# A change to a kernel

A Trainium2 kernel in raw Bass. Each change is traced through the code before it is run; then its result is given, and at the end why.

## The inputs

From the reference program:

~~~python
D_MODEL = 1024
BATCH = 1
SEQ = 256
DEPTH = 2
A_HEADS = 4
A_DK = 64
A_DV = 64
B_HEADS = 8
B_GROUPS = 2
B_HPG = B_HEADS // B_GROUPS
B_DH = 64
C_HEADS = 4
C_DH = 64
MIX_WIDTH = A_HEADS * A_DV + B_HEADS * B_DH + C_HEADS * C_DH
D_FF = 4 * D_MODEL
ROPE_THETA = 500000.0
ROT_DIM = B_DH // 4
EPS = 1e-6
NEG_BIG = -1e30
POS_BIG = 1e30
TINY = 1e-30
HGRN_CHUNK = 64
CMP_BLOCK = 32
CMP_STRIDE = 16
CMP_HIDDEN = 128
SEL_BLOCK = 64
SEL_TOPK = 16
WINDOW = 512
NSA_QBLOCK = 64
FOX_QBLOCK = 128
IN_SPLIT = (
    A_HEADS * A_DK, A_HEADS * A_DK, A_HEADS * A_DV, A_HEADS * A_DV,
    B_HEADS * B_DH,
    B_GROUPS * B_DH, B_GROUPS * B_DH,
    B_GROUPS * B_DH, B_GROUPS * B_DH,
    B_GROUPS * B_DH, B_GROUPS * B_DH,
    3 * B_HEADS,
    C_HEADS * C_DH, C_HEADS * C_DH, C_HEADS * C_DH, C_HEADS,
)
IN_WIDTH = sum(IN_SPLIT)
CTX_LEN = 256
GRID_W = 64
HALF = 0.5
D_FF_2 = 2816
N_ADA = 9
CONV_CH = 384
CONV_K = 31
N_HEADS = 8
Q_LORA = 384
KV_LORA = 256
QK_NOPE = 64
def setup_inputs(seed=0):
    out = dict(first_inputs(seed))
    for name, value in second_inputs(seed + 1).items():
        if name != "x":
            out[name + "_2"] = value
    return out
def setup_inputs(seed=0):
    import zlib
    import numpy as np
    out = dict(_drawn_inputs(seed))
    spreads = {}
    factors = {'norm1_g': 2.701,
     'hgrn_lb_logits': 4.128,
     'hgrn_onorm_g': 7.458,
     'nsa_qn_g': 8.0,
     'nsa_kn_g': 8.0,
     'nsa_cmp_pos': 8.0,
     'fox_qn_g': 8.0,
     'fox_kn_g': 8.0,
     'fox_fb': 54.104,
     'ctx_2': 8.0,
     'c_ctx_2': 3.484,
     'b_ada_2': 5.036,
     'g_ffn1_2': 8.0,
     'g_mix_2': 8.0,
     'b_dw_2': 63.257,
     'ln_g_conv_2': 64.0,
     'ln_b_conv_2': 64.0,
     'b_pw_conv_2': 50.68,
     'g_qnorm_2': 8.0,
     'w_uq_2': 4.855,
     'g_kvnorm_2': 8.0,
     'b_fourier_2': 57.067,
     'b_bgate_2': 41.358,
     'g_ffn2_2': 8.0,
     'g_final_2': 7.745}
    for name, (base, spread) in spreads.items():
        noise = np.random.default_rng([zlib.crc32(name.encode()), seed]).standard_normal(out[name].shape)
        drawn = base * np.exp(spread * noise) if base else spread * noise
        out[name] = jnp.asarray(drawn.astype(out[name].dtype))
    for name, factor in factors.items():
        out[name] = (out[name] * factor).astype(out[name].dtype)
    return out
~~~

## The kernel

This version passes the check below. Parts that the changes do not touch are left out, as marked.

~~~python
from contextlib import ExitStack
import numpy as np
import concourse.bass as bass
from concourse import mybir
F32 = mybir.dt.float32
U32 = mybir.dt.uint32
F32R = mybir.dt.float32r
ALU = mybir.AluOpType
ACT = mybir.ActivationFunctionType
AX_X = mybir.AxisListType.X
P = 128
D = 1024
KT = D // P
T = 256
TT = T // P
DEPTH = 2
EPS = 1e-6
NEG_BIG = -1e30
TINY = 1e-30
DH = 64
LN_SPLIT = 2.0 ** 60
LOG_EXP = "natural_log_exp_and_others"
N_CMP = 15
# ... lines 24 to 32 left out
QH = 8
# ... lines 34 to 38 left out
COL_GROUP = 32
COL_GROUPS = 4
class Product:
    def __init__(self, chunk, group, n, tiles, split, split0):
        self.chunk, self.group, self.n, self.tiles, self.cpg = chunk, group, n, tiles, len(tiles)
        self.split, self.split0 = split, split0
class Segment:
    def __init__(self, pattern, chunk, times, at):
        self.pattern, self.chunk, self.times, self.at = pattern, chunk, times, at
class Group:
# ... lines 49 to 57 stand in the diff
    plan, chunk, group, split0 = {}, 0, 0, 0
    order = []
    for l in range(DEPTH):
        order += [("in_t", l, 18, (8,), (0,)), ("in_a", l, 7, (8,), ()), ("cmp", l, 2, (8,) * 4, ()),
# ... lines 62 to 80 left out
def segments():
    out, seen, pos = [], {}, 0
    for lin in PLAN.values():
# ... lines 84 to 87 left out
        else:
            out.append(Segment(pattern, pos, times, dict(seen)))
        for w in pattern:
            seen[w] = seen.get(w, 0) + times
        pos += times * len(pattern)
    return out, seen
# ... lines 94 to 101 stand in the diff
    at, out = 0, {}
    for name, n in items:
        out[name] = (at, n)
# ... lines 105 to 114 left out
def shape_constants():
# ... lines 116 to 137 left out
    def rope(pos):
        ang = (pos.astype(np.float32)[None, :] * inv[:, None]).astype(np.float32)
        cs, sn = np.ones((P, len(pos))), np.zeros((P, len(pos)))
        for b in (0, 8, DH, DH + 8):
            cs[b:b + 8], sn[b:b + 8] = np.cos(ang), np.sin(ang)
        return cs, sn
    c["cos"], c["sin"] = rope(np.arange(T))
    cc, cs = rope(np.arange(N_CMP) * 16 + 31)
# ... lines 146 to 156 stand in the diff
    lv = np.zeros((P, 8, P))
    for n, L in enumerate(HG_LEVELS + (64,)):
        s, t = i[:, None], i[None, :]
        lv[:, n] = (s // (2 * L) == t // (2 * L)) & (s // L % 2 == 0) & (t // L % 2 == 1)
    lv[:, 7] = eye
    c["lvl"] = lv
# ... lines 163 to 183 left out
        for name, (at, n) in at_of.items():
# ... lines 185 to 189 left out
def pack_params(a):
    rows = {}
    def rep(v):
        return np.tile(v.reshape(1, -1), (P, 1))
    lb = a["hgrn_lb_logits"]
# ... lines 195 to 218 left out
        for name, (at, n) in at_of.items():
# ... lines 220 to 248 left out
        for lo, hi in ((256, 512), (0, 256), (1792, 1920), (2048, 2176), (1024, 1536), (2328, 2840),
                       (1536, 1792), (768, 1024)):
            halves(tiles(w[:, lo:hi]), 8)
        halves(tiles(np.concatenate([w[:, 2304:2328], w[:, 3096:3100]], 1)), 8)
        for lo, hi in ((512, 768), (1920, 2048), (2176, 2304), (2840, 3096)):
# ... lines 254 to 284 left out
        gate = tiles(a["w_bgate_2"][l])
# ... lines 286 to 308 left out
        self.qkn = sem("qkn")
# ... lines 310 to 312 left out
        self.lb = sem("lb")
        self.fa = sem("fa")
# ... lines 315 to 331 left out
        self.cmp_raw = sem("cmp_raw")
# ... lines 333 to 338 left out
        self.vc_done = sem("vc_done")
        self.att_s = sem("att_s")
        self.att_m = sem("att_m")
        self.att_e = sem("att_e")
        self.att_p = sem("att_p")
        self.att_t = sem("att_t")
        self.att_c = sem("att_c")
        self.att_v = sem("att_v")
        self.att_o = sem("att_o")
# ... lines 348 to 389 left out
def kernel_program(nc, streams, consts, params, x_cm, ctx_cm, out_cm, blocks=(1, 2)):
    with ExitStack() as stack:
# ... lines 392 to 417 left out
        small = sb("small", [P, 404])
        hid2 = hid[:, :].rearrange("p (m t) -> p m t", t=2 * T)
        sq = work[:, 4096:8192].rearrange("p (m t) -> p m t", t=2 * T)
        bank = [stack.enter_context(nc.psum_tensor(f"bank{b}", [P, 512], F32)) for b in range(8)]
        def carve(buffer, sizes):
            at, out = 0, []
            for n in sizes:
                out.append(buffer[:, at:at + n])
                at += n
            return out
        def const(k, name, **dims):
            at, n = CONST_SETS[k][0][name]
            v = (con0 if k == 0 else con12)[:, at:at + n]
            return v
        def param(name):
            k = 2 if "@@" in name else 1 if "@" in name else 0
            at, n = PARAM_SETS[k][0][name]
            return (par12 if k else par0)[:, at:at + n]
        limit = sum(x.n * x.cpg for x in PLAN.values()) if 2 in blocks else PLAN["ffn1", 0].chunk
        ident, ones_d = const(0, "ident"), const(0, "ones_d")
        blk64, rot = const(1, "blk64"), const(1, "rot")
# ... lines 439 to 445 stand in the diff
        gtk = const(1, "gtk").rearrange("p (t k) -> p t k", t=TT)
        lvl_u = const(1, "lvl").bitcast(U32).rearrange("p (n t) -> p n t", n=8)
        dft_c = const(2, "dft_c")
        dft_t = const(2, "dft_t").rearrange("p (t c k) -> p t c k", t=TT, c=2)
        HT = 2 * T
        proj_b, qkn_b, sq_b, sc_b, sc2_b = carve(hid, [18 * T, 10 * T, 10 * T, 4 * T, 2 * T])
        proj = proj_b.rearrange("p (m t) -> p m t", t=T)
        qkn = qkn_b.rearrange("p (m t) -> p m t", t=T)
# ... lines 454 to 456 left out
        qr = sqh[:, 0:4, :]
        kd = sq_b[:, 4 * T:8 * T].rearrange("p (g s t) -> p g s t", g=2, s=2)
        (sm_b, pr_b, pt_b, rstd, lnb, fa_b, gg, ee, qk, q8, vtok_b, sg, kc, sga, mix_b, ada_row) = carve(
            work, [1024, 1024, 1024, 512, 512, 2048, 512, 512, 512, 512, 1792, 512, 512, 512, 2048, 512])
        sm = sm_b.rearrange("p (u k) -> p u k", u=2)
        pr = pr_b.rearrange("p (u k) -> p u k", u=2)
        pt = pt_b.rearrange("p (u k) -> p u k", u=2)
        vtok = vtok_b.rearrange("p (t c) -> p t c", t=TT)
        bc_b = work[:, 0:2 * CMP_L * 2 * N_CMP]
# ... lines 466 to 475 stand in the diff
        q2 = hid[:, 10 * HT:18 * HT].rearrange("p (h t) -> p h t", t=HT)
        cvo = hid[:, 18 * HT:21 * HT].rearrange("p (m t) -> p m t", t=HT)
        att = z[:, 0:4, :]
        four = z[:, 6:10, :]
        (sm2_b, pr2_b, pt2_b, rstd2, lnb2, k2_b, v2_b, f1_b) = carve(
# ... lines 481 to 491 left out
        drained = [sem(f"drained{p}") for p in range(2)]
        s = Semaphores(sem)
        def turns(eng, lin, tail=0):
            per = period(lin.cpg)
            first = per if lin.chunk < SLOTS else 0
            end = (lin.n - tail) // per
            if end - first // per < 2:
                for m in range(lin.n):
                    yield Group(m, m, 0, per)
                return
            for m in range(first):
                yield Group(m, m, 0, per)
            with eng.Fori(first // per, end) as i:
                for j in range(per):
                    yield Group(i * per + j, j, i, per)
            for m in range(end * per, lin.n):
                yield Group(m, m, 0, per)
# ... lines 509 to 553 left out
        def splits_ahead(split, eng, lin, g, following=None):
# ... lines 555 to 562 left out
        def split_product(pe, lin, g, c, dst, wait_part, x_hi, x_lo, start=True, stop=True, order=None):
# ... lines 564 to 584 left out
        def parity(lin, g):
            return (lin.group + g.at) % 2
# ... lines 587 to 606 left out
        def ada_pe(pe, l, step):
            lin = PLAN["ada", l]
            for m in range(2 * step, min(2 * step + 2, lin.n)):
                g, q, c = Group(m, m, 0, lin.n), m // 4, m % 4
                if c == 0 and ADA_QUADS * l + q >= 2:
                    pe.wait_ge(s.ada_out, ADA_QUADS * l + q - 1)
                wait_weights(pe, lin, g, 0)
                for i in range(2):
                    k = 2 * c + i
                    rows = slice(k % COL_GROUPS * COL_GROUP, (k % COL_GROUPS + 1) * COL_GROUP)
                    mm = pe.matmul(ada_bank(l, q)[rows, :], cs[:, k, :],
                                   ring[:, slot_of(lin, g, 0), i * 4 * P:(i + 1) * 4 * P],
                                   start=(k < COL_GROUPS), stop=(k >= COL_GROUPS))
                mm.then_inc(used[slot_of(lin, g, 0)], 1)
            q = (step - 3) // 2
            if step % 2 == 1 and 0 <= q < ADA_QUADS:
                pe.wait_ge(s.ada_row, ADA_QUADS * l + q + 1)
                for j in range(4):
                    mm = pe.matmul(ada_bank(l, q)[:, 2 * j:2 * j + 2], ada_row[:, j * P:(j + 1) * P], fold,
                                   start=True, stop=True)
                mm.then_inc(s.ada_t, 1)
        def ada_act(act, l, step):
            q = (step - 2) // 2
            if step % 2 == 0 and 0 <= q < ADA_QUADS:
                lin = PLAN["ada", l]
                wait_products(act, lin, Group(4 * q + 3, 4 * q + 3, 0, lin.n))
                if ADA_QUADS * l + q >= 1:
                    act.wait_ge(s.ada_t, ADA_QUADS * l + q)
                act.activation(ada_row, ada_bank(l, q)[:, :], ACT.Copy).then_inc(s.ada_row, 1)
        def ada_dve(dve, l, step):
            q = (step - 4) // 2
            if step % 2 == 0 and 0 <= q < ADA_QUADS:
                dve.wait_ge(s.ada_t, ADA_QUADS * l + q + 1)
                c0 = 72 * l + 4 * q
                dve.tensor_tensor(mods[:, l, 8 * q:8 * q + 8].rearrange("p (m c) -> p m c", c=2),
                                  ada_bank(l, q)[:, 0:8].rearrange("p (m c) -> p m c", c=2),
                                  param("bada")[:, c0:c0 + 4].unsqueeze(2).broadcast_to([P, 4, 2]),
                                  ALU.add).then_inc(s.ada_out, 1)
        SHIFT, SCALE, GATE = (0, 3, 6), (1, 4, 7), (2, 5, 8)
# ... lines 646 to 652 left out
        def norm_act(act, n):
# ... lines 654 to 658 left out
            act.activation(rstd[:, 0:w], lnb[:, 0:w], ACT.Exp, scale=-0.5).then_inc(s.rstd, 1)
            if n < 2 * DEPTH:
                for k in range(KT):
                    act.wait_ge(s.norm_value, KT * n + k + 1)
                    act.activation(hn_hi[:, k, 0:w], sq[:, k, 0:w], ACT.Copy).then_inc(s.norm_hi, 1)
            elif is_split(n):
                l, which = divmod(n - 2 * DEPTH, 3)
                for k in range(KT):
                    act.wait_ge(s.norm_value, KT * n + k + 1)
                    for c in range(w // T):
                        t = slice(c * T, (c + 1) * T)
                        last = act.activation(hn_hi[:, k, t], sq[:, k, t], ACT.Identity,
                                              bias=modulation(l)[:, SHIFT[which], k, c:c + 1])
# ... lines 672 to 676 left out
        def norm_low(dve, n, k):
# ... lines 678 to 680 left out
            for c in range(w // T):
                t = slice(c * T, (c + 1) * T)
                last = dve.scalar_tensor_tensor(out=hn_lo[:, k, t], in0=sq[:, k, t],
# ... lines 684 to 855 stand in the diff
            return u, bank[4 + 2 * (u % 2)], bank[5 + 2 * (u % 2)]
        def hg_decayed(l, n):
            return l * (HG_STEPS - 1) + (n if n < NL + 1 else n - 1)
        def hg_pe(pe, l):
            for n in range(HG_STEPS):
# ... lines 861 to 866 left out
                for hh, b in enumerate((b0, b1)):
                    rows = slice(hh * DH, hh * DH + DH)
                    for kt in range(2):
                        for tt in range(1 if far else TT):
                            k0 = kt * T + tt * P
                            keys = (kc if diag else qk)[rows, k0:k0 + P]
                            q0 = k0 + P if far else k0
                            queries = (q8 if diag else qk)[rows, q0:q0 + P]
                            c0 = kt * P if far else (kt * 2 + tt) * P
# ... lines 876 to 880 left out
            for kt in range(2):
                for hh in range(2):
                    rows, c0 = slice(hh * DH, hh * DH + DH), 128 + (2 * kt + hh) * DH
                    for tt in range(TT):
                        dst = bank[4][rows, kt * T + tt * P:kt * T + (tt + 1) * P]
# ... lines 886 to 914 left out
            dve.tensor_tensor_scan(gg, const(1, "reset"), sg, 0.0, ALU.mult, ALU.add)
# ... lines 916 to 1029 left out
        def block1_pe(pe, l):
# ... lines 1031 to 1052 left out
            pe.wait_ge(s.qkn, l + 1)
# ... lines 1054 to 1062 left out
            for g in turns(pe, lin):
                wait_banks(pe, lin, g)
                pe.wait_ge(s.blocks, 2 * l + g.m + 1)
                for c in range(4):
                    wait_weights(pe, lin, g, c)
                    for i in range(8):
                        mm = pe.matmul(bank[2 * parity(lin, g)][:, 0:2 * N_CMP],
                                       ring[:, slot_of(lin, g, c), i * P:(i + 1) * P],
                                       bc_b[:, (g.m * CMP_L + 8 * c + i) * 2 * N_CMP:(g.m * CMP_L + 8 * c + i + 1) * 2 * N_CMP],
                                       start=(c == 0 and i == 0), stop=(c == 3 and i == 7))
                    mm.then_inc(used[slot_of(lin, g, c)], 1)
            pe.wait_ge(s.rope, 4 * l + 4)
# ... lines 1075 to 1088 stand in the diff
            attention_pe(pe, l, units_block1(l))
            pe.wait_ge(s.att_o, N_OUTS1 // DEPTH * (l + 1))
            hg_pe(pe, l)
            lin = PLAN["wo", l]
            for g in turns(pe, lin):
# ... lines 1094 to 1107 left out
        def block1_act(act, l):
# ... lines 1109 to 1111 left out
            if l == 0:
                act.wait_ge(s.lb, 1)
                act.activation(lb, lb, ACT.Exp).then_inc(s.lb, 1)
            lin = PLAN["in_t", l]
            for g, prev in turns_behind(act, lin):
                if g is not None:
                    splits_ahead(split_high, act, lin, g)
                if prev is not None:
                    wait_products(act, lin, prev)
                    act.activation(proj[:, prev.m, :], bank[2 * parity(lin, prev)][:, 0:T],
                                   ACT.Copy).then_inc(drained[parity(lin, prev)], 1)
            lin = PLAN["in_a", l]
            for g in turns(act, lin, tail=2):
                wait_products(act, lin, g)
                act.activation(vtok[:, :, g.m * P:(g.m + 1) * P],
                               bank[2 * parity(lin, g)][:, 0:T].rearrange("p (t c) -> p t c", t=TT),
                               ACT.Copy).then_inc(drained[parity(lin, g)], 1)
            act.drain()
            act.activation(sq_b, proj_b[:, 4 * T:14 * T], ACT.Square).then_inc(s.hn_sq, 1)
            for u in range(5):
                act.wait_ge(s.hn_ms, 5 * l + u + 1)
                act.activation(sq_b[:, u * 2 * T:(u + 1) * 2 * T], bank[4 + u % 2][:, :], ACT.Ln,
                               bias=eps_col).then_inc(s.hn_ln, 1)
            act.drain()
            act.activation(sq_b, sq_b, ACT.Exp, scale=-0.5).then_inc(s.hn_rs, 1)
            act.wait_ge(s.fox_in, l + 1)
            act.activation(lx, lx, ACT.Exp, scale=-1.0)
            act.drain()
            act.activation(ly, lx, ACT.Ln, bias=one_col).then_inc(s.fox_e, 1)
            act.activation(sg, proj_b[:, 0:2 * T], ACT.Sigmoid)
            act.activation(kc, proj_b[:, 0:2 * T], ACT.Sigmoid, scale=-1.0)
# ... lines 1143 to 1152 stand in the diff
            act.wait_ge(s.kc_ms, l + 1)
# ... lines 1154 to 1159 stand in the diff
            for g in turns(act, lin, tail=2):
                splits_ahead(split_high, act, lin, g, PLAN["up", l])
            norm_act(act, 2 * l + 1)
            lin = PLAN["up", l]
            for g, prev in turns_behind(act, lin):
                if g is not None:
                    splits_ahead(split_high, act, lin, g, PLAN["down", l])
                if prev is not None:
                    wait_products(act, lin, prev)
                    q = parity(lin, prev)
                    act.activation(tmp2[:, q, 0:T], bank[2 * q][:, 0:T], ACT.Relu).then_inc(drained[q], 1)
# ... lines 1171 to 1181 left out
        def norm1_dve(dve, n, gain):
# ... lines 1183 to 1186 left out
            for k in range(KT):
                dve.wait_ge(s.norm_hi, KT * n + k + 1)
                dve.tensor_tensor(hn_lo[:, k, 0:T], sq[:, k, 0:T], hn_hi[:, k, 0:T].bitcast(F32),
                                  ALU.subtract).then_inc(s.split_normed, 1)
# ... lines 1191 to 1194 left out
        def add_to_residual(dve, lin, following, context=False):
# ... lines 1196 to 1202 left out
            for g in turns(dve, lin, tail=2):
                split_following(dve, lin, g, following)
                wait_products(dve, lin, g)
                dve.tensor_tensor(res[:, g.m, 0:T], bank[2 * parity(lin, g)][:, 0:T], res[:, g.m, 0:T],
                                  ALU.add).then_inc(drained[parity(lin, g)], 1)
# ... lines 1208 to 1214 left out
        def bounds_dve(dve):
# ... lines 1216 to 1219 left out
            dve.tensor_tensor(lb[:, 2:4], b, lb_u[:, 0:2], ALU.subtract).then_inc(s.lb, 1)
# ... lines 1221 to 1235 left out
        def block1_dve(dve, l):
# ... lines 1237 to 1251 left out
            dve.tensor_tensor(lx, lx, ly, ALU.max).then_inc(s.fox_in, 1)
# ... lines 1253 to 1260 left out
            last.then_inc(s.qkn, 1)
# ... lines 1262 to 1266 left out
            for u in range(2):
# ... lines 1268 to 1271 left out
                dve.tensor_tensor(qr[:, 2 * u:2 * u + 2, :], qr[:, 2 * u:2 * u + 2, :], tmp,
                                  ALU.add).then_inc(s.rope, 1)
                dve.drain()
            for g in range(2):
# ... lines 1276 to 1279 left out
                dve.tensor_tensor(kd[:, g, :, :], kd[:, g, :, :], tmp, ALU.add).then_inc(s.rope, 1)
# ... lines 1281 to 1284 left out
            for st in range(TT):
                for h in range(4):
                    last = dve.tensor_scalar(fa[:, st, h, :], tri[:, st, :], lf[:, 4 * st + h:4 * st + h + 1], None,
                                             ALU.mult)
            last.then_inc(s.fa, 1)
            dve.wait_ge(s.kc_rs, l + 1)
            dve.scalar_tensor_tensor(out=kcn, in0=bank[4][:, 0:2 * N_CMP], scalar=param(f"kng@{l}"), in1=kcb,
# ... lines 1292 to 1304 stand in the diff
            norm1_dve(dve, 2 * l + 1, param(f"norm2@{l}"))
            lin = PLAN["up", l]
            for g, prev in turns_behind(dve, lin):
                if g is not None:
                    splits_ahead(split_low, dve, lin, g, PLAN["down", l])
                if prev is not None:
# ... lines 1311 to 1314 left out
                    dve.tensor_tensor(up_lo[:, prev.m, :], tmp3[:, q, 0:T], up_hi[:, prev.m, :].bitcast(F32),
                                      ALU.subtract).then_inc(s.up_lo, 1)
# ... lines 1317 to 1320 left out
        def block1_pool(pool, l):
# ... lines 1322 to 1332 left out
            for w in range(2):
                for g in range(2):
                    rows = slice(g * DH, g * DH + DH)
                    for h in range(2):
                        src = proj[rows, 14 + w, 16 * h:16 * h + 16 * N_CMP].rearrange("p (n l) -> p l n", l=16)
                        add = pos[rows, w, 16 * h:16 * h + 16].unsqueeze(2).broadcast_to([DH, 16, N_CMP])
# ... lines 1339 to 1346 left out
        def units_block2(l):
            out = [Unit("lat", tt, h=h) for tt in range(TT) for h in range(QH)]
            if seqs(l) == 2:
# ... lines 1350 to 1357 stand in the diff
            return out
        def latent_scores(pe, x):
            pe.wait_ge(s.att_e, x.u - 1)
            for j in range(x.heads):
                mm = pe.matmul(scores(x)[:, j * x.keys:(j + 1) * x.keys],
                               q2[0:QK, x.h + j, x.tt * P:(x.tt + 1) * P],
                               k2[0:QK, x.h + j, x.key0:x.key0 + x.keys], start=True, stop=True)
            mm.then_inc(s.att_s, 1)
        def latent_turn(pe, x):
            pe.wait_ge(s.att_p, x.u + 1)
            pe.wait_ge(s.att_c, x.u)
# ... lines 1369 to 1371 left out
        def latent_values(pe, x):
            pe.wait_ge(s.att_c, x.u + 1)
            pe.wait_ge(s.att_o, x.o - 1 if x.heads == 1 else x.o)
            kt = 4 // x.heads
            for j in range(x.heads):
                h = x.h + j
                rows = slice((h % 2) * DH, (h % 2) * DH + DH)
# ... lines 1379 to 1382 left out
            mm.then_inc(s.att_v, 1)
        def latent_max(dve, x):
            dve.wait_ge(s.att_s, x.u + 1)
            dve.wait_ge(s.att_e, x.u - 1)
# ... lines 1387 to 1390 left out
            dve.tensor_scalar(negmx[:, at:at + x.heads], mx[:, at:at + x.heads], -ATTN_SCALE, None,
                              ALU.mult).then_inc(s.att_m, 1)
        def latent_norm(dve, x):
            dve.wait_ge(s.att_e, x.u + 1)
# ... lines 1395 to 1401 left out
            last.then_inc(s.att_p, 1)
        def latent_exp(act, x):
            act.wait_ge(s.att_m, x.u + 1)
            act.wait_ge(s.att_t, x.u - 1)
            at = 2 * (x.u % 2)
            for j in range(x.heads):
                c = slice(j * x.keys, (j + 1) * x.keys)
                last = act.activation(pr[:, x.u % 2, c], scores(x)[:, c], ACT.Exp, scale=ATTN_SCALE,
                                      bias=negmx[:, at + j:at + j + 1], accum_out=smu[:, at + j:at + j + 1])
# ... lines 1411 to 1420 stand in the diff
        def gated_norm_dve(dve, l, which):
            n = 2 * DEPTH + 3 * l + which
            w = norm_width(n)
# ... lines 1424 to 1432 left out
        def gated_add(dve, l, lin, which, w, following, w_next):
# ... lines 1434 to 1437 left out
            for g in turns(dve, lin, tail=2):
# ... lines 1439 to 1445 left out
                last.then_inc(drained[parity(lin, g)], 1)
# ... lines 1447 to 1543 left out
        BRANCHES = (("mrg_conv", 3, 0), ("mrg_four", 4, 16), ("mrg_mla", 4, 8))
# ... lines 1545 to 1956 left out
        return nc.dram_tensor(name, v.shape, _mybir.dt.from_np(v.dtype), kind="ExternalInput").ap()
# ... lines 1958 to 1966 left out
~~~

## The check

Each version is built for the chip and then run in the instruction-level simulator with its race detector on. The run must end, and the outputs must be finite and agree with the reference within bounds. A version can fail by a data race, a semaphore race, a deadlock, NaN or inf, wrong values, a read of memory that it has not written, or a refusal by the build. The simulator fills memory that was never written with NaN and refuses most reads of bytes that still belong to an earlier tile.

## Change 1, to the kernel above

~~~diff
--- before.py
+++ after.py
@@ -49,9 +49,9 @@
     def __init__(self, m, at, i, per):
         self.m, self.at, self.i, self.per = m, at, i, per
 class Unit:
-    def __init__(self, kind, tt, h=0, g=0, hh=0, tile0=0, first=True, last=True):
-        self.kind, self.tt, self.h, self.g, self.hh, self.tile0 = kind, tt, h, g, hh, tile0
-        self.first, self.last, self.lo = first, last, hh * DH
+    def __init__(self, kind, tt, h=0, g=0, j=0, first=False, last=False):
+        self.kind, self.tt, self.h, self.g, self.j = kind, tt, h, g, j
+        self.first, self.last = first, last
 SLOTS = 4
 SLOT_TILES = 8
 def stream_plan():
@@ -94,8 +94,8 @@
 SEGMENTS, WIDTHS = segments()
 CONST_ALL = [("ident", P), ("ones_d", P), ("fold", 2)]
 CONST_1 = [("blk64", P), ("rot", P), ("dup", 2 * P), ("rotdup", 2 * P), ("cos", T), ("sin", T),
-           ("ccos", 2 * N_CMP), ("csin", 2 * N_CMP), ("causal", TT * T), ("cmask", TT * 2 * N_CMP),
-           ("cneg", TT * 2 * N_CMP), ("tri", TT * T), ("gtk", TT * T), ("reset", 2 * T), ("lvl", 8 * P)]
+           ("ccos", 2 * N_CMP), ("csin", 2 * N_CMP), ("causal", P), ("cmask", TT * N_CMP),
+           ("cneg", TT * N_CMP), ("own", QH), ("tri", TT * T), ("gtk", TT * T), ("reset", 2 * T), ("lvl", 8 * P)]
 CONST_2 = [("ones_ct", P), ("ones_kv", P), ("rot96", P), ("dft_c", 2 * P), ("dft_t", TT * 2 * T), ("mcos", T),
            ("msin", T)]
 def columns(items):
@@ -146,11 +146,12 @@
     c["ccos"], c["csin"] = np.tile(cc, (1, 2)), np.tile(cs, (1, 2))
     q = np.arange(T).reshape(TT, P)
     k = np.arange(T)
-    c["causal"] = np.where(k[None, None] <= q.T[:, :, None], 0.0, NEG_BIG)
+    c["causal"] = np.where(i[None, :] <= i[:, None], 0.0, NEG_BIG)
     end = np.arange(N_CMP) * 16 + 31
     seen = (end[None, None] <= q.T[:, :, None])
-    c["cmask"] = np.tile(seen[:, :, None, :], (1, 1, 2, 1)).astype(float)
-    c["cneg"] = np.where(np.tile(seen[:, :, None, :], (1, 1, 2, 1)), 0.0, NEG_BIG)
+    c["cmask"] = seen.astype(float)
+    c["cneg"] = np.where(seen, 0.0, NEG_BIG)
+    c["own"] = (i[:, None] // N_CMP == np.arange(QH)[None, :]).astype(float)
     c["tri"] = (q.T[:, :, None] <= k[None, None]).astype(float)
     c["gtk"] = (q.T[:, :, None] > k[None, None]).astype(float)
     c["reset"] = np.tile((np.arange(2 * T) % HG_CHUNK != 0).astype(float), (P, 1))
@@ -439,7 +440,7 @@
         dup = const(1, "dup").rearrange("p (g m) -> p g m", g=2)
         rotdup = const(1, "rotdup").rearrange("p (g m) -> p g m", g=2)
         cos, sin = const(1, "cos"), const(1, "sin")
-        causal = const(1, "causal").rearrange("p (t k) -> p t k", t=TT)
+        causal = const(1, "causal")
         cmask = const(1, "cmask").rearrange("p (t k) -> p t k", t=TT)
         cneg = const(1, "cneg").rearrange("p (t k) -> p t k", t=TT)
         tri = const(1, "tri").rearrange("p (t k) -> p t k", t=TT)
@@ -466,10 +467,15 @@
         bc = bc_b.rearrange("p (w l g n) -> p w l g n", w=2, l=CMP_L, g=2)
         fa = fa_b.rearrange("p (s h q) -> p s h q", s=TT, h=4)
         mixt = mix_b.rearrange("p (m t) -> p m t", t=T)
-        (mx, negmx, smu, rcp, lb, lb_t, lb_u, gate_b, lf, lx, ly, lz, qkg, hk, hv, kcn, kcb, krot, vc_b, eps_col,
-         one_col) = carve(small, [4, 4, 4, 4, 4, 4, 4, 48, 8, 8, 8, 8, 10, 30, 30, 30, 30, 30, 128, 1, 1])
+        (mx, negmx, smu, rcp, lb, lb_t, lb_u, gate_b, lf, lx, ly, lz, qkg, hk, hv, kcn, kcb, krot, c_max, c_sum, c_rcp,
+         eps_col, one_col) = carve(small, [4, 4, 4, 4, 4, 4, 4, 48, 8, 8, 8, 8, 10, 30, QH * N_CMP, 30, 30, 30, QH, QH,
+                                           QH, 1, 1])
         gate = gate_b.rearrange("p (t c) -> p t c", t=TT)
-        vc = vc_b.rearrange("p (g d) -> p g d", g=2)
+        heads_n = QH * N_CMP
+        own_b, c_sm, c_pt_b = carve(sm_b, [QH * DH, P, TT * P])
+        own_v = own_b.rearrange("p (h d) -> p h d", h=QH)
+        c_pt = c_pt_b.rearrange("p (t q) -> p t q", t=TT)
+        hv_heads = hv.rearrange("p (g r n) -> p g r n", g=2, n=N_CMP)
         tmp2 = sm_b.rearrange("p (u t) -> p u t", u=2)
         tmp3 = pr_b.rearrange("p (u t) -> p u t", u=2)
         z = hid[:, 0:10 * HT].rearrange("p (m t) -> p m t", t=HT)
@@ -684,172 +690,203 @@
                                                 scalar=modulation(l)[:, SHIFT[which], k, c:c + 1],
                                                 in1=hn_hi[:, k, t].bitcast(F32), op0=ALU.add, op1=ALU.subtract)
             last.then_inc(s.split_normed, 1)
+        EARLY = 6
         def units_block1(l):
             out = []
             for tt in range(TT):
+                out.append(Unit("cmp", tt))
                 for g in range(2):
-                    for hh in range(2):
-                        tile0 = 2 * g
-                        for kind in ("cmp", "slc", "win"):
-                            out.append(Unit(kind, tt, g=g, hh=hh, tile0=tile0,
-                                                       first=kind == "cmp", last=kind == "win"))
-                for hh in range(2):
-                    out.append(Unit("fox", tt, hh=hh))
+                    for j in range(2):
+                        out.append(Unit("slc", tt, g=g, j=j, first=True))
+                        out.append(Unit("win", tt, g=g, j=j, last=True))
+                for j in range(2):
+                    out.append(Unit("fox", tt, j=j, first=True, last=True))
             base, obase = l * len(out), l * sum(x.last for x in out)
-            o = 0
+            vbase = l * sum(x.kind != "cmp" for x in out)
+            o = v = 0
             for n, x in enumerate(out):
-                x.u, x.o, x.l = base + n, obase + o, l
-                x.keys = N_CMP if x.kind == "cmp" else T
+                x.u, x.o, x.v = base + n, obase + o, vbase + v
+                x.kt = 1 if x.kind == "cmp" else x.tt + 1
+                x.keys = N_CMP if x.kind == "cmp" else x.kt * P
+                x.scale = 1.0 if x.kind == "fox" else DH ** -0.5
                 o += x.last
+                v += x.kind != "cmp"
             return out
         N_UNITS1 = DEPTH * len(units_block1(0))
         N_OUTS1 = DEPTH * sum(x.last for x in units_block1(0))
+        N_VALUES1 = DEPTH * sum(x.kind != "cmp" for x in units_block1(0))
         def scores(x):
             return bank[4 + x.u % 2]
-        def head_cols(x):
-            return slice(x.lo, x.lo + DH)
+        def half_scores(x, hh):
+            return bank[4 + hh][:, x.u % 2 * T:(x.u % 2 + 1) * T]
         def unit_scores(pe, x):
             if x.u >= 2:
-                pe.wait_ge(s.att_m, x.u - 1)
-            q0 = x.tt * P
-            rows = slice(x.lo, x.lo + DH)
-            for j in range(2):
-                dst = scores(x)[:, j * x.keys:(j + 1) * x.keys]
+                pe.wait_ge(s.att_e, x.u - 1)
+            q = slice(x.tt * P, (x.tt + 1) * P)
+            if x.kind == "cmp":
+                for h in range(QH):
+                    rows = slice(h % 2 * DH, h % 2 * DH + DH)
+                    mm = pe.matmul(half_scores(x, h % 2)[:, h // 2 * N_CMP:(h // 2 + 1) * N_CMP], qr[rows, h // 2, q],
+                                   kcb[rows, h // 4 * N_CMP:(h // 4 + 1) * N_CMP], start=True, stop=True)
+                mm.then_inc(s.att_s, 1)
+                return
+            for hh in range(2):
+                rows = slice(hh * DH, hh * DH + DH)
+                dst = half_scores(x, hh)[:, 0:x.keys]
                 if x.kind == "fox":
-                    mm = pe.matmul(dst, qkn[rows, 6 + j, q0:q0 + P], qkn[rows, 8 + j, :], start=True, stop=False)
-                    for st in range(TT):
-                        mm = pe.matmul(dst, fa[:, st, 2 * j + x.hh, q0:q0 + P], gtk[:, st, :],
-                                       start=False, stop=(st == TT - 1))
+                    pe.matmul(dst, qkn[rows, 6 + x.j, q], qkn[rows, 8 + x.j, 0:x.keys], start=True, stop=False)
                 else:
-                    key = kcb[rows, x.g * N_CMP:(x.g + 1) * N_CMP] if x.kind == "cmp" else \
-                        kd[rows, x.g, 0 if x.kind == "slc" else 1, :]
-                    mm = pe.matmul(dst, qr[rows, x.tile0 + j, q0:q0 + P], key, start=True, stop=True)
+                    key = kd[rows, x.g, 0 if x.kind == "slc" else 1, 0:x.keys]
+                    pe.matmul(dst, qr[rows, 2 * x.g + x.j, q], key, start=True, stop=False)
+            for hh in range(2):
+                dst = half_scores(x, hh)[:, 0:x.keys]
+                if x.kind == "fox":
+                    for st in range(x.kt):
+                        pe.matmul(dst, fa[:, st, 2 * x.j + hh, q], gtk[:, st, 0:x.keys], start=False, stop=False)
+                mm = pe.matmul(dst[:, x.keys - P:x.keys], ident, causal, start=False, stop=True)
             mm.then_inc(s.att_s, 1)
         def unit_turn(pe, x):
             pe.wait_ge(s.att_p, x.u + 1)
             if x.u >= 1:
                 pe.wait_ge(s.att_c, x.u)
-            kt = 1 if x.kind == "cmp" else TT
-            kw = min(x.keys, P)
-            for j in range(2):
-                for k in range(kt):
-                    mm = pe.transpose(bank[6][0:kw, (j * kt + k) * P:(j * kt + k + 1) * P],
-                                      pr[:, x.u % 2, j * x.keys + k * P:j * x.keys + k * P + kw], ident)
+            if x.kind == "cmp":
+                mm = pe.transpose(bank[6][0:heads_n, 0:P], pr[:, x.u % 2, 0:heads_n], ident)
+            else:
+                for c in range(2 * x.kt):
+                    mm = pe.transpose(bank[6][:, c * P:(c + 1) * P], pr[:, x.u % 2, c * P:(c + 1) * P], ident)
             mm.then_inc(s.att_t, 1)
         VCOL = {"slc": 384, "win": 512, "fox": 640}
+        def out_cols(x):
+            return slice(x.o % 2 * P, x.o % 2 * P + P)
         def unit_values(pe, x):
+            if x.kind == "cmp":
+                return
             pe.wait_ge(s.att_c, x.u + 1)
             if x.first and x.o >= 2:
                 pe.wait_ge(s.att_o, x.o - 1)
-            kt = 1 if x.kind == "cmp" else TT
-            for j in range(2):
-                dst = bank[7][head_cols(x), j * P:(j + 1) * P]
-                for k in range(kt):
-                    if x.kind == "cmp":
-                        v, p_t = vc[0:N_CMP, x.g, :], pt[0:N_CMP, x.u % 2, j * P:(j + 1) * P]
-                    else:
-                        head = 2 * j + x.hh if x.kind == "fox" else x.g
-                        c0 = VCOL[x.kind] + head * DH
-                        v, p_t = vtok[:, k, c0:c0 + DH], pt[:, x.u % 2, (j * kt + k) * P:(j * kt + k + 1) * P]
-                    mm = pe.matmul(dst, v, p_t, start=(x.first and j == 0 and k == 0),
-                                   stop=(x.last and k == kt - 1), skip_group_check=True)
+            if x.kind == "slc":
+                h = 4 * x.g + 2 * x.j
+                pe.matmul(bank[7][:, out_cols(x)], own_b[0:heads_n, h * DH:(h + 2) * DH], c_pt[0:heads_n, x.tt, :],
+                          start=True, stop=False, skip_group_check=True)
+            for k in range(x.kt):
+                for hh in range(2):
+                    head = 2 * x.j + hh if x.kind == "fox" else x.g
+                    c0 = VCOL[x.kind] + head * DH
+                    mm = pe.matmul(bank[7][hh * DH:(hh + 1) * DH, out_cols(x)], vtok[:, k, c0:c0 + DH],
+                                   pt[:, x.v % 2, (hh * x.kt + k) * P:(hh * x.kt + k + 1) * P],
+                                   start=(x.kind == "fox" and k == 0), stop=(x.last and k == x.kt - 1),
+                                   skip_group_check=True)
             mm.then_inc(s.att_v, 1)
         def attention_pe(pe, l, units):
+            unit_scores(pe, units[0])
             for n in range(len(units) + 2):
-                ada_pe(pe, l, n)
-                if n < len(units):
-                    unit_scores(pe, units[n])
+                if n + 1 < len(units):
+                    unit_scores(pe, units[n + 1])
+                ada_pe(pe, l, EARLY + n)
                 if 1 <= n <= len(units):
                     unit_turn(pe, units[n - 1])
                 if n >= 2:
                     unit_values(pe, units[n - 2])
-        def unit_mask(dve, x):
+        def unit_max(dve, x):
             dve.wait_ge(s.att_s, x.u + 1)
             if x.u >= 2:
                 dve.wait_ge(s.att_e, x.u - 1)
-            n = 2 * x.keys
-            src = scores(x)[:, 0:n].rearrange("p (j k) -> p j k", j=2)
-            dst = sm[:, x.u % 2, 0:n].rearrange("p (j k) -> p j k", j=2)
             if x.kind == "cmp":
-                add = cneg[:, x.tt, :].rearrange("p (j k) -> p j k", j=2)
-            else:
-                add = causal[:, x.tt, :].unsqueeze(1).broadcast_to([P, 2, T])
-            dve.scalar_tensor_tensor(out=dst, in0=src, scalar=1.0 if x.kind == "fox" else DH ** -0.5, in1=add,
-                                     op0=ALU.mult, op1=ALU.add)
-            dve.drain()
-            dve.tensor_reduce(mx[:, 2 * (x.u % 2):2 * (x.u % 2) + 2], dst, AX_X, ALU.max)
-            dve.drain()
-            dve.tensor_scalar(negmx[:, 2 * (x.u % 2):2 * (x.u % 2) + 2], mx[:, 2 * (x.u % 2):2 * (x.u % 2) + 2],
-                              -1.0, None, ALU.mult).then_inc(s.att_m, 1)
+                dst = c_sm[:, 0:heads_n].rearrange("p (h k) -> p h k", h=QH)
+                pairs_of = c_sm[:, 0:heads_n].rearrange("p (m hh k) -> p m hh k", hh=2, k=N_CMP)
+                for hh in range(2):
+                    src = half_scores(x, hh)[:, 0:heads_n // 2].rearrange("p (m k) -> p m k", m=QH // 2)
+                    dve.scalar_tensor_tensor(out=pairs_of[:, :, hh, :], in0=src, scalar=x.scale,
+                                             in1=cneg[:, x.tt, :].unsqueeze(1).broadcast_to([P, QH // 2, N_CMP]),
+                                             op0=ALU.mult, op1=ALU.add)
+                dve.drain()
+                dve.tensor_reduce(c_max, dst, AX_X, ALU.max)
+                dve.drain()
+                dve.tensor_tensor(dst, dst, c_max.unsqueeze(2).broadcast_to([P, QH, N_CMP]),
+                                  ALU.subtract).then_inc(s.att_m, 1)
+                return
+            at = 2 * (x.u % 2)
+            for hh in range(2):
+                dve.tensor_reduce(mx[:, at + hh:at + hh + 1], half_scores(x, hh)[:, 0:x.keys], AX_X, ALU.max)
+            dve.drain()
+            dve.tensor_scalar(negmx[:, at:at + 2], mx[:, at:at + 2], -x.scale, None, ALU.mult).then_inc(s.att_m, 1)
         def unit_norm(dve, x):
             dve.wait_ge(s.att_e, x.u + 1)
             at = 2 * (x.u % 2)
-            n = 2 * x.keys
-            p_u = pr[:, x.u % 2, 0:n].rearrange("p (j k) -> p j k", j=2)
             if x.kind == "cmp":
-                dve.tensor_tensor(p_u, p_u, cmask[:, x.tt, :].rearrange("p (j k) -> p j k", j=2), ALU.mult)
+                p_u = pr[:, x.u % 2, 0:heads_n].rearrange("p (h k) -> p h k", h=QH)
+                dve.tensor_tensor(p_u, p_u, cmask[:, x.tt, :].unsqueeze(1).broadcast_to([P, QH, N_CMP]), ALU.mult)
                 dve.drain()
-                dve.tensor_reduce(smu[:, at:at + 2], p_u, AX_X, ALU.add)
+                dve.tensor_reduce(c_sum, p_u, AX_X, ALU.add)
                 dve.drain()
-            dve.tensor_scalar(smu[:, at:at + 2], smu[:, at:at + 2], TINY, None, ALU.max)
-            dve.drain()
+                dve.tensor_scalar(c_sum, c_sum, TINY, None, ALU.max)
+                dve.drain()
+                dve.reciprocal(c_rcp, c_sum)
+                dve.drain()
+                dve.tensor_tensor(c_rcp, c_rcp, gate[:, x.tt, 0:QH], ALU.mult)
+                dve.drain()
+                dve.tensor_tensor(p_u, p_u, c_rcp.unsqueeze(2).broadcast_to([P, QH, N_CMP]),
+                                  ALU.mult).then_inc(s.att_p, 1)
+                return
             dve.reciprocal(rcp[:, at:at + 2], smu[:, at:at + 2])
             dve.drain()
             if x.kind != "fox":
-                br = ("cmp", "slc", "win").index(x.kind)
-                c0 = br * 8 + 4 * x.g + x.hh
-                dve.tensor_tensor(rcp[:, at:at + 2], rcp[:, at:at + 2], gate[:, x.tt, c0:c0 + 3:2], ALU.mult)
+                c0 = (8 if x.kind == "slc" else 16) + 4 * x.g + 2 * x.j
+                dve.tensor_tensor(rcp[:, at:at + 2], rcp[:, at:at + 2], gate[:, x.tt, c0:c0 + 2], ALU.mult)
                 dve.drain()
-            for j in range(2):
-                last = dve.tensor_scalar(pr[:, x.u % 2, j * x.keys:(j + 1) * x.keys],
-                                         pr[:, x.u % 2, j * x.keys:(j + 1) * x.keys],
-                                         rcp[:, at + j:at + j + 1], None, ALU.mult)
+            for hh in range(2):
+                c = slice(hh * x.keys, (hh + 1) * x.keys)
+                last = dve.tensor_scalar(pr[:, x.u % 2, c], pr[:, x.u % 2, c], rcp[:, at + hh:at + hh + 1], None,
+                                         ALU.mult)
             last.then_inc(s.att_p, 1)
         def attention_dve(dve, l, units):
             for n in range(len(units) + 2):
-                ada_dve(dve, l, n)
+                if n < len(units):
+                    unit_max(dve, units[n])
+                ada_dve(dve, l, EARLY + n)
                 if 1 <= n <= len(units):
                     unit_norm(dve, units[n - 1])
-                if n < len(units):
-                    unit_mask(dve, units[n])
         def unit_exp(act, x):
             act.wait_ge(s.att_m, x.u + 1)
             if x.u >= 2:
                 act.wait_ge(s.att_t, x.u - 1)
+            if x.kind == "cmp":
+                act.activation(pr[:, x.u % 2, 0:heads_n], c_sm[:, 0:heads_n], ACT.Exp).then_inc(s.att_e, 1)
+                return
             at = 2 * (x.u % 2)
-            for j in range(2):
-                last = act.activation(pr[:, x.u % 2, j * x.keys:(j + 1) * x.keys],
-                                      sm[:, x.u % 2, j * x.keys:(j + 1) * x.keys], ACT.Exp,
-                                      bias=negmx[:, at + j:at + j + 1], accum_out=smu[:, at + j:at + j + 1])
+            for hh in range(2):
+                c = slice(hh * x.keys, (hh + 1) * x.keys)
+                last = act.activation(pr[:, x.u % 2, c], half_scores(x, hh)[:, 0:x.keys], ACT.Exp, scale=x.scale,
+                                      bias=negmx[:, at + hh:at + hh + 1], accum_out=smu[:, at + hh:at + hh + 1])
             last.then_inc(s.att_e, 1)
         def unit_copy(act, x):
             act.wait_ge(s.att_t, x.u + 1)
-            if x.u >= 2:
-                act.wait_ge(s.att_v, x.u - 1)
-            kw = min(x.keys, P)
-            n = 2 * P if x.kind == "cmp" else 4 * P
-            act.activation(pt[0:kw, x.u % 2, 0:n], bank[6][0:kw, 0:n], ACT.Copy).then_inc(s.att_c, 1)
+            if x.kind == "cmp":
+                act.activation(c_pt[0:heads_n, x.tt, :], bank[6][0:heads_n, 0:P], ACT.Copy).then_inc(s.att_c, 1)
+                return
+            if x.v >= 2:
+                act.wait_ge(s.att_v, x.v - 1)
+            n = 2 * x.kt * P
+            act.activation(pt[:, x.v % 2, 0:n], bank[6][:, 0:n], ACT.Copy).then_inc(s.att_c, 1)
         def unit_out(act, x):
             if not x.last:
                 return
-            act.wait_ge(s.att_v, x.u + 1)
-            t0 = x.tt * P
-            m0 = 6 if x.kind == "fox" else 2 + x.tile0
-            act.activation(mixt[head_cols(x), m0:m0 + 2, t0:t0 + P],
-                           bank[7][head_cols(x), 0:2 * P].rearrange("p (j q) -> p j q", j=2),
+            act.wait_ge(s.att_v, x.v + 1)
+            m = 6 + x.j if x.kind == "fox" else 2 + 2 * x.g + x.j
+            act.activation(mixt[:, m, x.tt * P:(x.tt + 1) * P], bank[7][:, out_cols(x)],
                            ACT.Copy).then_inc(s.att_o, 1)
         def attention_act(act, l, units):
             for n in range(len(units) + 2):
-                ada_act(act, l, n)
                 if n < len(units):
                     unit_exp(act, units[n])
                 if 1 <= n <= len(units):
                     unit_copy(act, units[n - 1])
                 if n >= 2:
                     unit_out(act, units[n - 2])
+                ada_act(act, l, EARLY + n)
         NL = len(HG_LEVELS)
         HG_STEPS = NL + 3
-        MIX_STEPS = len(units_block1(0)) + 2
+        MIX_STEPS = EARLY + len(units_block1(0)) + 2
         MIX_ORDER = (2, 3, 4, 5, 6, 7, 0, 1)
         def hg_banks(l, n):
             u = l * HG_STEPS + n
@@ -1075,14 +1112,16 @@
             wait_drained(pe, lin, 0)
             pe.matmul(bank[4][:, 0:2 * N_CMP], param(f"w2k@{l}"), hk, start=True, stop=True).then_inc(s.cmp_raw, 1)
             wait_drained(pe, lin, 1)
-            for g in range(2):
-                mm = pe.matmul(bank[5][0:N_CMP, g * DH:(g + 1) * DH], hv[:, g * N_CMP:(g + 1) * N_CMP],
-                               param(f"w2v@{l}"), start=True, stop=True)
-            mm.then_inc(s.cmp_raw, 1)
+            pe.matmul(bank[5][0:heads_n, 0:DH], hv, param(f"w2v@{l}"), start=True, stop=True).then_inc(s.cmp_raw, 1)
+            for n in range(2):
+                ada_pe(pe, l, n)
             pe.wait_ge(s.kc_sq, l + 1)
             pe.matmul(bank[6][:, 0:2 * N_CMP], blk64, krot, start=True, stop=True).then_inc(s.kc_ms, 1)
+            ada_pe(pe, l, 2)
             pe.wait_ge(s.kc_n, l + 1)
             pe.matmul(bank[7][:, 0:2 * N_CMP], rot, kcn, start=True, stop=True).then_inc(s.kc_rot, 1)
+            for n in range(3, EARLY):
+                ada_pe(pe, l, n)
             pe.wait_ge(s.kc_done, l + 1)
             pe.wait_ge(s.vc_done, l + 1)
             pe.wait_ge(s.fa, l + 1)
@@ -1143,10 +1182,14 @@
             act.activation(sga, proj_b[:, 16 * T:18 * T], ACT.Sigmoid)
             act.activation(gate, vtok[:, :, 0:24], ACT.Sigmoid).then_inc(s.sig, 1)
             lin = PLAN["cmp", l]
-            for g, dst in zip(turns(act, lin), (hk, hv)):
+            for g in turns(act, lin):
                 wait_products(act, lin, g)
-                act.activation(dst, bank[2 * parity(lin, g)][:, 0:2 * N_CMP],
-                               ACT.Gelu_apprx_tanh).then_inc(drained[parity(lin, g)], 1)
+                src = bank[2 * parity(lin, g)][:, 0:2 * N_CMP]
+                if g.m == 0:
+                    act.activation(hk, src, ACT.Gelu_apprx_tanh).then_inc(drained[parity(lin, g)], 1)
+                else:
+                    src = src.rearrange("p (g n) -> p g n", g=2).unsqueeze(2).broadcast_to([P, 2, 4, N_CMP])
+                    act.activation(hv_heads, src, ACT.Gelu_apprx_tanh).then_inc(drained[parity(lin, g)], 1)
             act.preload_act_table_set(LOG_EXP)
             act.wait_ge(s.cmp_raw, 2 * l + 1)
             act.activation(krot, bank[4][:, 0:2 * N_CMP], ACT.Square).then_inc(s.kc_sq, 1)
@@ -1154,6 +1197,8 @@
             act.activation(kcb, bank[6][:, 0:2 * N_CMP], ACT.Ln, bias=eps_col)
             act.drain()
             act.activation(kcb, kcb, ACT.Exp, scale=-0.5).then_inc(s.kc_rs, 1)
+            for n in range(EARLY):
+                ada_act(act, l, n)
             attention_act(act, l, units_block1(l))
             hg_act(act, l)
             lin = PLAN["wo", l]
@@ -1292,13 +1337,17 @@
                                      op0=ALU.mult, op1=ALU.mult).then_inc(s.kc_n, 1)
             dve.drain()
             dve.wait_ge(s.cmp_raw, 2 * l + 2)
-            dve.tensor_copy(vc_b[0:N_CMP, :], bank[5][0:N_CMP, 0:2 * DH]).then_inc(s.vc_done, 1)
+            dve.tensor_tensor(own_v[0:heads_n], bank[5][0:heads_n, 0:DH].unsqueeze(1).broadcast_to([heads_n, QH, DH]),
+                              const(1, "own")[0:heads_n, :].unsqueeze(2).broadcast_to([heads_n, QH, DH]),
+                              ALU.mult).then_inc(s.vc_done, 1)
             dve.wait_ge(s.kc_rot, l + 1)
             dve.tensor_tensor(kcb, kcn, const(1, "ccos"), ALU.mult)
             dve.tensor_tensor(krot, bank[7][:, 0:2 * N_CMP], const(1, "csin"), ALU.mult)
             dve.drain()
             dve.tensor_tensor(kcb, kcb, krot, ALU.add).then_inc(s.kc_done, 1)
             dve.wait_ge(s.sig, l + 1)
+            for n in range(EARLY):
+                ada_dve(dve, l, n)
             attention_dve(dve, l, units_block1(l))
             hg_dve(dve, l)
             add_to_residual(dve, PLAN["wo", l], PLAN["up", l])
@@ -1350,8 +1399,9 @@
                 out += [Unit("ctx", TT + tt, h=2 * x) for tt in range(TT) for x in range(QH // 2)]
             u0 = N_UNITS1 + sum(len(units_block2(i)) for i in range(l))
             o0 = N_OUTS1 + sum(len(units_block2(i)) for i in range(l))
+            v0 = N_VALUES1 + sum(len(units_block2(i)) for i in range(l))
             for n, x in enumerate(out):
-                x.u, x.o = u0 + n, o0 + n
+                x.u, x.o, x.v = u0 + n, o0 + n, v0 + n
                 x.heads = 1 if x.kind == "lat" else 2
                 x.keys = 4 * P // x.heads
                 x.key0 = 0 if x.kind == "lat" else T
@@ -1411,10 +1461,10 @@
             last.then_inc(s.att_e, 1)
         def latent_copy(act, x):
             act.wait_ge(s.att_t, x.u + 1)
-            act.wait_ge(s.att_v, x.u - 1)
+            act.wait_ge(s.att_v, x.v - 1)
             act.activation(pt[:, x.u % 2, :], bank[6][:, :], ACT.Copy).then_inc(s.att_c, 1)
         def latent_out(act, x):
-            act.wait_ge(s.att_v, x.u + 1)
+            act.wait_ge(s.att_v, x.v + 1)
             rows = slice((x.h % 2) * DH, (x.h % 2) * DH + DH) if x.heads == 1 else slice(0, P)
             act.activation(att[rows, x.h // 2, x.tt * P:(x.tt + 1) * P], bank[7][rows, 0:P],
                            ACT.Copy).then_inc(s.att_o, 1)
~~~

### Trace

1. Hunks in order.
 - `Unit`: drops `hh` and `tile0`, adds `j`.
 - Constants: `causal` shrinks to P columns, `cmask`/`cneg` to TT*N_CMP, and `own` (8 columns) is new.
 - `small` is carved anew: `hv` 120 wide, `c_max`, `c_sum` and `c_rcp` added, `vc_b` gone. `sm_b` is carved into `own_b`, `c_sm` and `c_pt`.
 - Units: one `cmp` unit per `tt`, and slc/win/fox units over head pairs. `half_scores` places head hh in bank 4+hh, columns `u % 2 * T`. Output goes to bank 7, columns `o % 2 * P`. `x.v` now counts `att_v`.
 - Scores issue one unit ahead, and six ada steps move before attention.
 - Setup: `hv` is replicated per head, and `own_v` is built from bank 5 by the Vector engine.
 - Block 2: `x.v` replaces `x.u` in the `att_v` waits.

2. Space. `small`: 28+48+32+10+30+120+90+24+2 = 384, within 404. `sm_b`: 512+128+256 = 896, within 1024. `sm_b` lies under `bc_b` (1920 columns of `work`), which the cmp products read. `own_v` is written after `dve.wait_ge(s.cmp_raw, 2 * l + 2)`, and that increment sits on a matmul issued after those products. The Trainium skill states that matmuls complete in program order, so the reuse is ordered.

3. Is the compressed value path indexed consistently? `hv` columns are (g, r, n), so bank 5 row is 15*h + n for h = 4g + r. `own` is one where `i // 15 == h`. Hence `own_b[0:120, h*64:(h+2)*64]` selects the rows of heads h and h+1, h = 4g + 2j. `c_pt` rows carry the same 15*h + n. Gate columns `c0 + 4g + 2j` for two heads agree. For a fully masked row, `c_max` is -1e30, the difference is 0, exp gives 1, `cmask` zeroes it, and TINY guards the reciprocal. The values are finite.

4. Do accumulation bits survive? For `slc`, the own matmul starts bank 7 over all rows; slc and win then add with `start=False`. Fox starts separately on rows 0–63 and 64–127, which are different quadrants. Clearing bits over the other column half loses no data, because that group has already stopped. In score banks each start precedes that bank's accumulating matmuls, and cmp products never accumulate. This holds.

5. Do the counts close without deadlock? Units per layer: 2*(1+8+2) = 22; values 20; outs 12. MIX_STEPS is 6+22+2 = 30, and the former code had 28+2 = 30, so later ada steps keep their numbers.
 - First trip, u=0: PE issues scores(0), then scores(1) without a wait.
 - Middle, n=5: scores(6) needs `att_e >= 5`, exp(4), whose `att_t >= 3` comes from turn(2), issued at trip 3.
 - Last, n=23: values(21) needs copy(21), from Activation trip 22.
 - Early ada: PE step 3 needs `ada_row` from Activation step 2, which needs products 0–3 from PE steps 0 and 1; PE step 5 needs Activation step 4, which needs `ada_t >= 1` from PE step 3. Vector's early steps follow `kc_done`, so PE can pass.
 No cycle appears.

6. Are the SBUF slots ordered? `pr[u % 2]` is rewritten after `att_t >= u-1`, the turn of u-2. `pt[v % 2]` is rewritten after `att_v >= v-1`, values of v-2. `negmx` is rewritten after `att_e >= u-1`. `c_sm` returns eleven units later. `c_pt` is indexed by `tt`, and slc waits on `att_c`. Each closes.

7. Are the score banks ordered between engines? Formerly `scores(x)` was `bank[4 + x.u % 2]`, so consecutive units used different banks. Now `bank[4 + hh][:, x.u % 2 * T:...]` puts both units in each of banks 4 and 5, on all 128 output rows. Take u=2, slc, and u=3, win. Vector reads unit 2 after `att_s >= 3`, from `half_scores(x, 0)`, bank 4 columns 0–127. PE issues scores(3) after `att_e >= 2`, meaning exp of units 0 and 1, and writes bank 4 columns 256–383. No wait orders unit_max(2) against scores(3): neither `att_s >= 3` nor `att_e >= 2` mentions the other access.

8. Could data dependence keep them apart anyway? scores(3) can begin when exp(1) ends. unit_max(2) needs `att_e >= 1` and scores(2), both available by then. Nothing makes either finish first. exp(2) also reads bank 4 on the Activation engine while scores(3) writes it. In addition exp(1), bank 4 columns 256 up, and unit_max(2), columns 0 up, are two readers: unit_max(2) waits only for exp(0).

9. Do disjoint columns make this legal? The Trainium skill's PSUM page says two different engines in one bank and 32-partition quadrant at once raise PSUM_COLLISION even at disjoint columns, reads against reads included, with wrong data for colliding readers. The score accesses share bank and all four quadrants, so the column split does not separate them.

10. Bank 7 has the same form. For consecutive fox units with outputs 4 and 5, values of output 5 wait only `att_o >= 4`, which is out(3). out(4) may still be reading columns 0–127 of bank 7 while PE writes columns 128–255. The former code alternated `head_cols`, rows 0–63 against 64–127, which are different quadrants; the new one uses all rows. Bank 6 stays safe, since turn(u) waits `att_c >= u`.

11. Operand legality: the hv activation reads a PSUM broadcast over four dims, the 120-row transpose fits 128 partitions, and Vector operations here have at most one PSUM tensor input. PE row tiles 0–63 and 64–127 write banks 4 and 5 respectively, so no two row tiles share a bank at once.

12. Weighing: arithmetic, counts and SBUF reuse close. What stays open is unordered access by PE, Vector and Activation to banks 4, 5 and 7, met from the first attention units. Columns differ, so a detector working by bytes alone would be silent; one that applies the bank rule should report it. The forecast is a PSUM bank conflict, ahead of any wrong values.

Verdict before the run: it fails with a data race (chance of passing: 36 in 100).

### Result

The version failed with a data race.

~~~text
PsumBankConflict: PSUM bank conflict (core 0): DVE READ(bank4) and the earlier PE WRITE(bank4) both use PSUM bank 4, partitions 0-31, and nothing orders them: the earlier instruction is PE instruction #667 and engine DVE is only synchronized with PE instructions through #664.
Prior Instruction I-1809 :  PE Matmult out=[dt.float32@bank4_set+256:[[512, 128], [1, 128]]] in=[dt.float32@con12_60_set+1340:[[4096, 128], [1, 128]], dt.float32@con0_59_set:[[258, 128], [1, 128]]] start_tensor_calc=False stop_tensor_calc=True tile_size=(128, 128) tile_position=(0, 0) 
Current Instruction I-12472 : DVE TensorScalarPtr wait:S[att_s]>=1 out=[dt.float32@work_56_set+512:[[14336, 128], [30, 4], [1, 15]]] in=[dt.float32@bank4_set:[[512, 128], [1, 60]], 0.125, dt.float32@con12_60_set+1498:[[4096, 128], [0, 4], [1, 15]]] op0=AluOpType.mult reverse0=False op1=AluOpType.add reverse1=False apply_transpose=False is_tensor_scalar_addr=False is_scalar_tensor_tensor=True is_tensor_tensor_scan=False negate_second_output=False 
~~~

## Trying a fix

Step 7 found this. The DVE READ of bank4 is the compressed unit 0's, columns 0-59; PE #667 at bank4+256 is unit 1's `causal` matmul, issued one unit ahead. Scores must wait for the previous exp; step 10's bank 7 needs the previous output copied.

~~~diff
--- before.py
+++ after.py
@@ -721,6 +721,6 @@
             return bank[4 + hh][:, x.u % 2 * T:(x.u % 2 + 1) * T]
         def unit_scores(pe, x):
-            if x.u >= 2:
-                pe.wait_ge(s.att_e, x.u - 1)
+            if x.u >= 1:
+                pe.wait_ge(s.att_e, x.u)
             q = slice(x.tt * P, (x.tt + 1) * P)
             if x.kind == "cmp":
@@ -763,6 +763,6 @@
                 return
             pe.wait_ge(s.att_c, x.u + 1)
-            if x.first and x.o >= 2:
-                pe.wait_ge(s.att_o, x.o - 1)
+            if x.first and x.o >= 1:
+                pe.wait_ge(s.att_o, x.o)
             if x.kind == "slc":
                 h = 4 * x.g + 2 * x.j
~~~

exp(u-1) follows unit_max(u-1), so scores(u) and, through `att_s`, unit_max(u) find banks 4 and 5 idle; bank 7 is likewise free. At trip n, scores(n+1) needs exp(n), whose `att_t >= n-1` comes from trip n-1, and values(n-2) needs at most out(n-3), whose inputs also precede it, so no cycle forms. The early ada steps on left-out banks, or wrong values that the conflict hid, remain the risk. Chance of passing: 80 in 100.

The patched version passed the check.

The run shows that the two waits together pass the check; the patched version was not run on a chip, and neither hunk was tested alone. The patch cures the fault by order. It gives up scores(u) overlapping exp(u-1), so the column halves no longer buffer, and a first value product overlapping the previous `unit_out`. "Scores must wait for the previous exp" is too strong: separate banks would serve, and a `cmp` unit's exp reads only `c_sm`.

## Why change 1 failed

The deciding rule is the message's: bank and partitions, not columns. The Trainium skill's PSUM page agrees. Before the change, `scores(x)` alternated banks 4 and 5 between units, and `head_cols` alternated partition halves in bank 7.

A chip would be harmed when the two overlap: the PSUM page records an error status and mostly wrong data for the reader, even at disjoint columns. Not run on a chip.

The trace in hindsight. The forecast was right, by the true cause. Steps 7 and 9 decided it, and step 5 already had the reported pair's opening: "PE issues scores(0), then scores(1) without a wait".

Step 7 is false in "Take u=2, slc, and u=3, win": the list runs `cmp` 0, `slc` 1, `win` 2, `slc` 3. Its waits and columns hold for either kind.

Step 2's "1920 columns" rests on `CMP_L`, whose line is left out. Step 3 misstates the gate columns as `c0 + 4g + 2j`: in the code `c0` already contains `4 * x.g + 2 * x.j`, and the slice is `c0:c0 + 2`. Its conclusion stands.

Step 12's doubt whether the detector goes by bytes or by bank is settled: by bank and partitions. Step 10's bank 7 overlap was not reached by the failing run; the code leaves it unordered. The patched version lacks it, since `pe.wait_ge(s.att_o, x.o)` waits for the previous copy out.

To carry over. When a change doubles a PSUM buffer by column halves of one bank instead of by banks, and issues the next unit's matmuls ahead, check that a wait orders every two different engines' accesses to that bank wherever they share a 32-partition quadrant, two reads included.
